# A change to a kernel

A Trainium2 kernel in Tile. Each change is traced through the code before it is run; then its result is given, and at the end why.

## The inputs

From the reference program:

~~~python
D_MODEL = 1024
BATCH = 1
SEQ = 1024
DEPTH = 2
GRID_W = 64
CTX_LEN = 256
N_MIXERS = 2
RET_HEADS = 4
RET_QK_DIM = D_MODEL // RET_HEADS
RET_V_DIM = 2 * D_MODEL // RET_HEADS
RET_CHUNK = 128
DECAY_EXP_FWD = 5.0
DECAY_EXP_BWD = 5.5
ROPE_BASE = 10000.0
CONV_WIDTH = 3
FFN_HIDDEN = -(-8 * D_MODEL // (3 * 256)) * 256
N_RET_LAYERS = (DEPTH + N_MIXERS - 1) // N_MIXERS
N_CONV_LAYERS = DEPTH // N_MIXERS
EPS = 1e-6
kernel_name = "hybrid_retention_shortconv_dit"
_drawn_inputs = setup_inputs
def setup_inputs(seed: int = 0) -> dict:
    key = jax.random.key(seed)
    ks = jax.random.split(key, 20)
    D, F = D_MODEL, FFN_HIDDEN
    nrm = jax.random.normal
    f32 = jnp.float32
    return {
        "x": nrm(ks[0], (BATCH, SEQ, D), f32),
        "c": nrm(ks[1], (BATCH, D), f32),
        "ctx": nrm(ks[2], (BATCH, CTX_LEN, D), f32),
        "c_ctx": nrm(ks[3], (D,), f32),
        "ada_w": nrm(ks[4], (DEPTH, D, 6 * D), f32) * (0.5 * D ** -0.5),
        "ada_b": nrm(ks[5], (DEPTH, 6 * D), f32) * 0.02,
        "norm_mix": 1.0 + 0.02 * nrm(ks[6], (DEPTH, D), f32),
        "norm_ffn": 1.0 + 0.02 * nrm(ks[7], (DEPTH, D), f32),
        "ret_w_qkvg": nrm(ks[8], (N_RET_LAYERS, D, 6 * D), f32) * D ** -0.5,
        "ret_w_o": nrm(ks[9], (N_RET_LAYERS, 2 * D, D), f32) * (2 * D) ** -0.5,
        "conv_w_in": nrm(ks[10], (N_CONV_LAYERS, D, 3 * D), f32) * D ** -0.5,
        "conv_w": nrm(ks[11], (N_CONV_LAYERS, CONV_WIDTH, D), f32) * CONV_WIDTH ** -0.5,
        "conv_w_out": nrm(ks[12], (N_CONV_LAYERS, D, D), f32) * D ** -0.5,
        "ffn_w1": nrm(ks[13], (DEPTH, D, F), f32) * D ** -0.5,
        "ffn_w3": nrm(ks[14], (DEPTH, D, F), f32) * D ** -0.5,
        "ffn_w2": nrm(ks[15], (DEPTH, F, D), f32) * F ** -0.5,
        "final_norm": 1.0 + 0.02 * nrm(ks[16], (D,), f32),
    }
def setup_inputs(seed=0):
    import zlib
    import numpy as np
    out = dict(_drawn_inputs(seed))
    spreads = {}
    factors = {'norm_mix': 3.885, 'norm_ffn': 6.457, 'final_norm': 2.85}
    for name, (base, spread) in spreads.items():
        noise = np.random.default_rng([zlib.crc32(name.encode()), seed]).standard_normal(out[name].shape)
        drawn = base * np.exp(spread * noise) if base else spread * noise
        out[name] = __import__('jax').numpy.asarray(drawn.astype(out[name].dtype))
    for name, factor in factors.items():
        out[name] = (out[name] * factor).astype(out[name].dtype)
    return out
~~~

## The kernel

This version passes the check below. Parts that the changes do not touch are left out, as marked.

~~~python
from collections import deque
from contextlib import ExitStack
import numpy as np
import concourse.bass as bass
import concourse.tile as tile
from concourse import mybir
from concourse._compat import with_exitstack
from concourse.masks import make_identity
F32 = mybir.dt.float32
F32R = mybir.dt.float32r
I32 = mybir.dt.int32
AF = mybir.ActivationFunctionType
ALU = mybir.AluOpType
P = 128
D = 1024
T = 1024
CTX = 256
TB = 512
NTB = T // TB
KT = D // P
HEADS = 4
DK = 256
DV = 512
NCH = T // P
NCX = CTX // P
FH = 2816
FT = FH // P
EPS = 1e-6
OT = HEADS * DV // P
ADA = ((0, 2), (0, 4), (0, 3), (0, 5), (1, 1), (1, 0), (1, 2), (1, 4), (1, 3), (1, 5))
C_ADAB = 0
C_NMIX = 96
C_NFFN = 112
C_FIN = 128
C_CONV = 136
N_COLS = 160
N_UNITS = 38
N_EXTRA = 6
N_TILES = 12
W_AHEAD = 8
G_AHEAD = 3
ADA_EARLY = 42
@with_exitstack
def hybrid_kernel(ctx: ExitStack, tc: tile.TileContext, a: dict):
    nc = tc.nc
    const = ctx.enter_context(tc.tile_pool(name="const", bufs=1))
    up = ctx.enter_context(tc.tile_pool(name="up", bufs=N_UNITS))
    tp = ctx.enter_context(tc.tile_pool(name="tp", bufs=N_TILES))
    sm = ctx.enter_context(tc.tile_pool(name="sm", bufs=4))
    dr = ctx.enter_context(tc.tile_pool(name="dr", bufs=1, space=bass.MemoryType.DRAM))
    pp = ctx.enter_context(
        tc.tile_pool(name="pp", bufs=8, space=bass.MemoryType.PSUM, reuse_waits="tile")
    )
    def unit():
        return up.tile([P, 2, 512], F32R, tag="u", name="u")
    def raw():
        return up.tile([P, 1024], F32, tag="u", name="raw")
    def ttile():
        return tp.tile([P, 512], F32, tag="t", name="tt")
    first_phase = ExitStack()
    extra = {"e": first_phase.enter_context(tc.tile_pool(name="ep", bufs=N_EXTRA))}
    def raw2():
        return extra["e"].tile([P, 1024], F32, tag="e", name="raw2")
    def next_phase():
        first_phase.close()
        extra["l"] = ctx.enter_context(tc.tile_pool(name="lp", bufs=2 * N_EXTRA))
    def ttile2():
        return extra["l"].tile([P, 512], F32, tag="l", name="t2")
    def bank():
        return pp.tile([P, 512], F32, tag="p", name="ps")
    cols = const.tile([P, N_COLS], F32, name="cols")
    nc.sync.dma_start(cols, a["cols"])
    cc = const.tile([P, KT, 2], F32, name="cc")
    nc.sync.dma_start(cc, a["cc"])
    sc = const.tile([P, KT, 2], F32, name="sc")
    nc.scalar.activation(sc, cc, AF.Silu)
    ident = const.tile([P, P], F32, name="ident")
    make_identity(nc, ident)
    ones = const.tile([P, P], F32, name="ones")
    nc.vector.memset(ones, 1.0)
    hooks = deque()
    def nothing():
        pass
    def unit_done(n=1):
        for _ in range(n):
            if hooks:
                work = hooks.popleft()
                work()
                if work is nothing:
                    return
    def flush():
        while hooks:
            hooks.popleft()()
    def split(dst_hi, dst_lo, src, eng=None):
        nc.scalar.copy(dst_hi, src)
        (eng or nc.vector).tensor_sub(dst_lo, src, dst_hi.bitcast(F32))
    def mm3(ps, w_hi, w_lo, x_hi, x_lo, first, last, group=True):
        kw = {} if group else {"skip_group_check": True}
        nc.tensor.matmul(ps, w_hi, x_lo, start=first, stop=False, **kw)
        nc.tensor.matmul(ps, w_lo, x_hi, start=False, stop=False, **kw)
        nc.tensor.matmul(ps, w_hi, x_hi, start=False, stop=last, **kw)
    def rsqrt(dst, v, n):
        s = sm.tile([P, 8], I32, tag="rs_i", name="rs_i")
# ... lines 104 to 109 left out
        for _ in range(3):
            u = sm.tile([P, 8], F32, tag="rs_u", name="rs_u")
# ... lines 112 to 118 left out
    def to_scale(s, gain):
        nc.vector.scalar_tensor_tensor(s, s, 1.0, gain, op0=ALU.add, op1=ALU.mult)
    def ada_raw(b):
        out = []
        for half in range(2):
            r = raw()
            nc.sync.dma_start(r, a["ada_w"][b, :, half * 1024 : (half + 1) * 1024])
            out += [r[:, k * 256 : (k + 1) * 256] for k in range(4)]
        return out
    mods = {k: const.tile([P, KT], F32, name=f"ada_{k[0]}_{k[1]}") for k in ADA}
    gains = {(0, 4): C_NFFN, (1, 1): C_NMIX + 8, (1, 4): C_NFFN + 8}
    c_row = const.tile([P, D], F32, name="c_row")
    ada_w, ada_sums = {}, {}
    def ada_load(t):
        if t < ADA_EARLY:
            r = raw()
            ada_w[t] = [r[:, :512], r[:, 512:]]
            nc.sync.dma_start(r, a["ada_t"][t])
        elif t < len(ADA) * KT:
            ada_w[t] = [ttile2(), ttile2()]
            for e in range(2):
                nc.sync.dma_start(ada_w[t][e], a["ada_t"][t][:, e * 512 : (e + 1) * 512])
    def ada_start():
        nc.sync.dma_start(c_row, a["c_row"].to_broadcast([P, D]))
        nc.scalar.activation(c_row, c_row, AF.Silu)
        ada_load(0)
        ada_load(1)
    def ada_next():
# ... lines 147 to 153 left out
        if ct == 0:
            ada_sums[i, n] = sm.tile([P, 2, KT], F32, tag="ada", name="ada")
# ... lines 156 to 169 left out
    def until(ready):
        while not ready():
            hooks.popleft()()
    def urgent(work):
        hooks.extendleft(reversed(work))
    def ada_both(i, chunk, mid=nothing):
# ... lines 176 to 194 left out
        out = const.tile([P, KT, 2], F32, name=f"adab_{i}_{chunk}")
# ... lines 196 to 200 left out
        return out
    def sq_add(acc, h, first, n=512, eng=nc.vector):
        if first:
            nc.scalar.activation(acc[:, :n], h, AF.Square)
        else:
            s = ttile()
            nc.scalar.activation(s[:, :n], h, AF.Square)
            eng.tensor_tensor(acc[:, :n], acc[:, :n], s[:, :n], op=ALU.add)
    def rstd(acc, nb, ps):
        for j in range(nb):
            nc.tensor.matmul(
                ps[:, j : j + 1], acc[:, j * P : (j + 1) * P], ones[:, 0:1],
                start=True, stop=True,
            )
        v = sm.tile([P, 8], F32, tag="rs_v", name="rs_v")
        nc.vector.tensor_scalar(
            v[:, :nb], ps[:, :nb], 1.0 / D, EPS, op0=ALU.mult, op1=ALU.add
        )
        y = sm.tile([P, 8], F32, tag="rs_y", name="rs_y")
        rsqrt(y[:, :nb], v[:, :nb], nb)
        return y
    def rstd_diag(acc, n):
        nb = n // P
        y = rstd(acc, nb, bank())
        dg = ttile()
        for j in range(nb):
            nc.vector.tensor_scalar(
                dg[:, j * P : (j + 1) * P], ident, y[:, j : j + 1], None, op0=ALU.mult
            )
        return dg
    def spread(dg, n):
        rb = bank()
        nc.tensor.matmul(rb[:, :n], ones, dg[:, :n], start=True, stop=True)
        return rb
    def modulated(dst_hi, dst_lo, h, s, sh, rb, n, eng=None):
        nc.vector.scalar_tensor_tensor(
            h, h, s, rb[:, :n], op0=ALU.mult, op1=ALU.mult
        )
        if eng is None:
            nc.scalar.activation(dst_hi, h, AF.Identity, bias=sh)
            nc.vector.scalar_tensor_tensor(
                dst_lo, h, sh, dst_hi.bitcast(F32), op0=ALU.add, op1=ALU.subtract
            )
        else:
            nc.scalar.activation(h, h, AF.Identity, bias=sh)
            split(dst_hi, dst_lo, h, eng)
    def load_raw(src, nk, alloc=raw):
        out = []
        for j in range(2):
            r = alloc()
            nc.sync.dma_start(r[:, : nk * P], src[:, j * nk * P : (j + 1) * nk * P])
            out.append(r)
        return out
# ... lines 254 to 256 left out
        def part(j, kt, n):
            if room[1] == 4:
                room[:] = unit(), 0
            u, used = room
            s = slice(used * P, (used + n) * P)
            split(u[:, 0, s], u[:, 1, s], raws[j][:, kt * P : (kt + n) * P])
            for k in range(n):
                c = slice((used + k) * P, (used + k + 1) * P)
                out[kt + k, j] = (u[:, 0, c], u[:, 1, c])
            room[1] += n
# ... lines 267 to 277 left out
    def load_pair(src, nk):
        out = {}
        for step in pair_steps(out, src, nk):
            step()
        return out
    def grouped(steps, n):
        def run(i):
            for step in steps[i : i + n]:
                step()
        return [lambda i=i: run(i) for i in range(0, len(steps), n)]
    def product(xs, w, nk, tb, j):
        ps = bank()
        for kt in range(nk):
            x = xs[kt, tb]
            mm3(ps, *w[kt, j], x[:, 0], x[:, 1], kt == 0, kt == nk - 1)
        return ps
    def linear(xs, nk, blocks, order, pops):
        ws = {}
        def weights(n):
            if n < len(blocks) and n not in ws:
                src = blocks[n][0]
                ws[n] = src if isinstance(src, dict) else load_pair(src, nk)
        weights(0)
        for tb in order:
# ... lines 302 to 308 left out
    def in_parts(src):
        u = unit()
        split(u[:, 0], u[:, 1], src)
        return u
    S_X = {1: (0, 0), 2: (1, 0), 3: (1, 1)}
    S_ALL = range(1, 8)
    S_AHEAD = 4
    def x_parts(xc, n, kt, t):
        u = unit()
        split(u[:, 0], u[:, 1], t)
        xc[n][kt] = u
    def x_sums(xc, b, kt):
        x11, x12, x21, x22 = (b[kt + 4 * i, j] for i in range(2) for j in range(2))
        def step(n, dst, p, q):
            nc.vector.tensor_sub(dst, p, q)
            x_parts(xc, n, kt, dst)
        def seven():
            nc.vector.tensor_sub(x21, x21, x12)
            step(7, x12, x12, x11)
# ... lines 328 to 332 left out
        }
    def winograd(xc, blocks, tail, alloc=raw, order=(0, 1), also=nothing):
        seq = [(0, 2), (0, 1)]
        for p in range(len(blocks)):
# ... lines 337 to 339 left out
        def load(p, j):
            if p < len(blocks):
                r = alloc()
                nc.sync.dma_start(r, blocks[p][0][:, j * 1024 : (j + 1) * 1024])
                raws[p] = [*raws.get(p, ()), r[:, :512], r[:, 512:]]
# ... lines 345 to 365 left out
        def loads():
            load(0, 0)
            load(0, 1)
        ahead = [loads] + [lambda i=i: weight(i) for i in range(S_AHEAD)]
        return ahead, lambda: winograd_products(xc, blocks, tail, seq, ws, weight, order, also)
    def winograd_products(xc, blocks, tail, seq, ws, weight, order, also):
        banks, m = {}, {}
        for i, (p, n) in enumerate(seq):
# ... lines 374 to 409 left out
    def spilled(name, *counts, shape=(P, 512)):
        if not counts:
            return dr.tile(list(shape), F32, name=name)
        return [spilled(f"{name}_{i}", *counts[1:], shape=shape) for i in range(counts[0])]
# ... lines 414 to 422 left out
    def piece(src):
        out = []
        for e in range(2):
            r = raw2()
            nc.sync.dma_start(r, src[:, e * 1024 : (e + 1) * 1024])
            out += [r[:, :512], r[:, 512:]]
        return out
# ... lines 430 to 433 left out
    acc = ttile()
    for kt, h in enumerate(ch):
# ... lines 436 to 442 left out
    def ctx_load(n):
        if n < 2 * len(ctx_blocks):
            c_raws[n] = piece(ctx_blocks[n // 2][n % 2])
    def ctx_weight(b, kt):
        if b < len(ctx_blocks):
            c_ws[b, kt] = in_parts(c_raws[2 * b + kt // 4][kt % 4])
    def middle():
        rb = spread(box["dg"], CTX)
        for kt, h in enumerate(ch):
            nc.vector.scalar_tensor_tensor(
                h, h, s1[:, kt, 1:2], rb[:, :CTX], op0=ALU.mult, op1=ALU.mult
            )
        ctx_load(0)
        ctx_load(1)
        for kt in range(4):
            ctx_weight(0, kt)
    sh1 = ada_both(0, 0, middle)
    ac = {}
    for kt, h in enumerate(ch):
# ... lines 462 to 472 left out
    def load_x(tb):
        for kt in range(KT):
            nc.sync.dma_start(xt[kt, tb], a["xT"][kt, tb])
    def x_hooks(tb):
        box = {}
        def sq(k2):
            if k2 == 0:
                box["acc"] = ttile()
            for kt in (2 * k2, 2 * k2 + 1):
                sq_add(box["acc"], xt[kt, tb], kt == 0, TB, nc.gpsimd)
        def diag():
            box["dg"] = rstd_diag(box["acc"], TB)
        def mod(k2):
            if k2 == 0:
                box["rb"] = spread(box["dg"], TB)
            for kt in (2 * k2, 2 * k2 + 1):
                h = xt[kt, tb]
                nc.vector.scalar_tensor_tensor(
                    h, h, s1[:, kt, 0:1], box["rb"], op0=ALU.mult, op1=ALU.mult
                )
                nc.scalar.activation(h, h, AF.Identity, bias=sh1[:, kt, 0:1])
# ... lines 494 to 498 left out
    def x_operand(n, kt):
        if n in S_X:
            i, j = S_X[n]
            x_parts(xc, n, kt, xt[kt + 4 * i, j])
            return
        if kt not in x_made:
            x_made[kt] = x_sums(xc, xt, kt)
        x_made[kt][n]()
    def operand_hooks(n):
        return [lambda kt=kt: x_operand(n, kt) for kt in range(4)]
    kdec = const.tile([P, HEADS, NCH + NCX, 2], F32, name="kdec")
    nc.scalar.dma_start(kdec, a["kdec"])
    odec = const.tile([P, HEADS, 2], F32, name="odec")
# ... lines 512 to 518 left out
    ss = [sm.tile([P, NCH], F32, name=f"ss{h}", bufs=1) for h in range(HEADS)]
    ys = [sm.tile([P, NCH], F32, name=f"ys{h}", bufs=1) for h in range(HEADS)]
    def chunk(n, d):
        return NCH + n if n < NCX else (n - NCX if d == 0 else NCH + NCX - 1 - n)
    def get(key, src):
        if key not in loaded:
            t = ttile2() if key[0] in roomy else ttile()
            nc.sync.dma_start(t, src)
            loaded[key] = t
    def load_update(h, n, d):
        c = chunk(n, d)
        get(("k", h, c // 2, d), k_d[h][c // 2])
        get(("v", h, c), v_d[h][c])
    def load_read(h, n, d):
        c = chunk(n, d)
        for m in range(2):
            get(("q", h, c // 4, m), q_d[h][m][c // 4])
        if d == 0:
            get(("s", h, c // 4), s_d[h][c // 4])
            get(("v", h, c), v_d[h][c])
    def value(h, c):
        if (h, c) not in vs:
            v = loaded["v", h, c]
            t = unit()
            nc.scalar.copy(t[:, 0], v)
            nc.gpsimd.tensor_sub(t[:, 1], v, t[:, 0].bitcast(F32))
            vs[h, c] = t
    def prepare_update(h, n, d):
        c = chunk(n, d)
        k = loaded["k", h, c // 2, d][:, (c % 2) * DK : (c % 2 + 1) * DK]
        kd = kdec[:, h, c, d : d + 1]
        pool, tag = (up, "u") if h == 0 and n <= NCX else (tp, "t")
        t = pool.tile([P, 2, DK], F32R, tag=tag, name="kh")
        nc.scalar.activation(t[:, 0], k, AF.Copy, scale=kd)
        nc.vector.scalar_tensor_tensor(
            t[:, 1], k, kd, t[:, 0].bitcast(F32), op0=ALU.mult, op1=ALU.subtract
        )
        kh[h, n, d] = t
        value(h, c)
    def prepare_read(h, n, d):
        if d == 0:
            value(h, chunk(n, d))
    def prepare_queries(h, n, d):
        c = chunk(n, d)
        if (h, c // 4) not in qh:
            qh[h, c // 4] = []
            for m in range(2):
                t = unit()
                split(t[:, 0], t[:, 1], loaded["q", h, c // 4, m])
                qh[h, c // 4].append(t)
        if d == 0 and (h, c // 4) not in sh:
            t = unit()
            split(t[:, 0], t[:, 1], loaded["s", h, c // 4])
            sh[h, c // 4] = t
# ... lines 573 to 596 left out
        t0 = slice((c % 4) * P, (c % 4 + 1) * P)
# ... lines 598 to 615 left out
        nc.scalar.activation(sq, o, AF.Square, accum_out=ss[h][:, c : c + 1])
    def rms(h):
        vv = sm.tile([P, 8], F32, tag="rs_v", name="rs_v")
        nc.vector.tensor_scalar(vv, ss[h], 1.0 / DV, EPS, op0=ALU.mult, op1=ALU.add)
        rsqrt(ys[h], vv, NCH)
    def gate(h, c):
        if c < NCH:
            gt = ttile()
            nc.sync.dma_start(gt, g_d[h][c])
            gates[h, c] = gt
# ... lines 626 to 639 left out
    def o_finish():
        while o_late:
            o_late.pop()()
# ... lines 643 to 651 left out
        def part(*k):
            return o_parts[p, *k, c4 // 2]
        def store(dst, src):
            if c4 % 2:
                nc.gpsimd.dma_start(dst[:, c4 - 1 : c4 + 1].rearrange("p c x -> p (c x)"), src)
# ... lines 657 to 681 left out
    def ahead(i, on_read, on_update, d):
        if i < len(seq):
            if seq[i][0] is not None:
                on_read(*seq[i][0], d)
            for u in seq[i][1]:
                on_update(*u, d)
    roomy = ["v", "k"]
    def start():
        for i in range(3):
            for d in range(2):
                ahead(i, load_read, load_update, d)
        for d in range(2):
            ahead(0, prepare_read, prepare_update, d)
        roomy.remove("k")
    def no_update(h, n, d):
        pass
    def ctx_out(b, t, ps):
        out = ttile()
        nc.scalar.copy(out, ps)
        if b >= 2:
            nc.scalar.dma_start(v_d[b - 2][NCH + t], out)
            return
        for e in range(2):
            nc.scalar.dma_start(
                k_d[2 * b + e][NCH // 2][:, t * DK : (t + 1) * DK], out[:, e * DK : (e + 1) * DK]
            )
# ... lines 708 to 711 left out
        for kt in range(4, KT):
# ... lines 713 to 729 left out
    T_ORDER = (2, 1, 5, 6, 7, 4, 3)
    T_PIECE = {2: ("12",), 1: ("11",), 5: ("21", "22")}
    def by_tokens(blocks):
        seq = [(p, n) for p in range(len(blocks)) for n in T_ORDER]
        raws, ws = {}, {}
        def load_piece(p, name):
            raws[p, name] = piece(blocks[p][0][int(name[0]) - 1, int(name[1]) - 1])
        def load(i):
            if i < len(seq):
                p, n = seq[i]
                for name in T_PIECE.get(n, ()):
                    load_piece(p, name)
            if 2 <= i < len(seq) + 2 and seq[i - 2][1] == 6:
                load_piece(seq[i - 2][0], "12")
        def weight(i, kt):
            if i < len(seq):
                p, n = seq[i]
                wa, wb, wc, wd = (
                    raws[p, k][kt] if (p, k) in raws else None for k in ("11", "12", "21", "22")
                )
                src = {1: wa, 2: wb, 3: wb, 4: wd, 5: wc, 6: wc}.get(n)
# ... lines 751 to 760 left out
        def loads():
            load(0)
            load(1)
        ahead = [loads] + [lambda kt=kt: weight(0, kt) for kt in range(4)]
        return ahead, lambda at={}: by_tokens_products(blocks, seq, ws, load, weight, at)
    def by_tokens_products(blocks, seq, ws, load, weight, at):
        banks, m = {}, {}
        for i, (p, n) in enumerate(seq):
            if i in at:
                at[i]()
            load(i + 2)
            until(lambda: len(xc[n]) == 4 and len(ws) >= 4)
            consume = blocks[p][1]
            w = [ws.pop((i, kt)) for kt in range(4)]
            for t in range(4):
                weight(i + 1, t)
                first = n in (1, 2, 5)
                where = {2: "b", 5: "c", 3: "c"}.get(n, "a"), t
                if first:
                    banks[where] = bank()
                ps = banks[where]
                for kt in range(4):
                    x = xc[n][kt][:, :, t * P : (t + 1) * P]
                    mm3(
                        ps, x[:, 0], x[:, 1], w[kt][:, 0], w[kt][:, 1],
                        first and kt == 0, kt == 3, False,
                    )
                if n in (2, 6, 7):
                    m[n, t] = ttile()
                    nc.scalar.copy(m[n, t], ps)
                if n in (1, 3):
                    r = m.pop((2 if n == 1 else 6, t))
                    nc.vector.tensor_add(r, r, ps)
                    consume(0, t if n == 1 else 4 + t, r, True)
                if n == 7:
                    r = m.pop((7, t))
                    nc.vector.tensor_add(r, r, banks["c", t])
                    consume(1, 4 + t, r, True)
                if n == 4:
                    consume(1, t, ps, False)
                unit_done()
                if t % 2:
                    blocks[p][2]()
    def turned(h, c0, k2):
        ps = bank()
        for e in range(2):
            for m in range(2):
                o = e * DK + m * P
                nc.tensor.transpose(ps[:, o : o + P], k2[m][:, e * P : (e + 1) * P], ident)
        t = ttile()
        nc.scalar.copy(t, ps)
        nc.scalar.dma_start(k_d[h][c0 // 2], t)
    def scores(h, tb, qs, ks):
        ps = bank()
        for c in range(4):
            o = c * P
# ... lines 817 to 822 left out
        nc.vector.tensor_tensor(
            t.rearrange("p (c i) -> p c i", c=4), ps.rearrange("p (c i) -> p c i", c=4),
            mask[:, h].unsqueeze(1).to_broadcast([P, 4, P]), op=ALU.mult,
        )
        nc.scalar.dma_start(s_d[h][tb], t)
    rope = {}
    def load_rope():
        rope["t"] = [raw(), raw()]
        for e in range(2):
            nc.scalar.dma_start(rope["t"][e], a["rope"][:, e])
        mask_t = ttile()
        nc.scalar.dma_start(mask_t, a["mask"])
        rope["mask"] = mask_t.rearrange("p (h i) -> p h i", h=HEADS)
    def rotary(alloc, done):
        early = {}
        def consume(j, tb, ps, own):
            if tb not in early:
                early[tb] = ps
                return
            cos, sin = (r[:, tb * TB : (tb + 1) * TB] for r in rope["t"])
            x = early.pop(tb)
            first, other = (sin, cos) if j == 0 else (cos, sin)
            r, c = alloc(), ttile()
            out = [r[:, :TB], r[:, TB:]]
            nc.gpsimd.tensor_tensor(out[0], x, first, op=ALU.mult)
            nc.gpsimd.tensor_tensor(x, x, other, op=ALU.mult)
            nc.vector.tensor_tensor(c, ps, sin if j else cos, op=ALU.mult)
            nc.vector.tensor_tensor(out[1], ps, cos if j else sin, op=ALU.mult)
            def sums():
                if j:
                    nc.vector.tensor_sub(out[0], out[0], c)
                else:
                    nc.vector.tensor_sub(out[0], c, out[0])
                nc.vector.tensor_add(out[1], out[1], x)
                done(tb, out)
            urgent([nothing, sums])
# ... lines 859 to 861 left out
        def queries(tb, out):
            qs[tb] = out
            for m in range(2):
                nc.scalar.dma_start(q_d[h][m][tb], out[m])
        def keys(tb, ks):
            def both():
                for e in range(2):
                    turned(h, tb * 4 + e * 2, [k[:, e * 2 * P : (e + 1) * 2 * P] for k in ks])
            hooks.extend([lambda: scores(h, tb, qs[tb], ks), both])
# ... lines 871 to 874 left out
    def valued(p):
        def consume(j, c, ps, own):
            t = ps
            if not own:
                t = ttile()
                nc.scalar.copy(t, ps)
            nc.scalar.dma_start(v_d[2 * p + j][c], t)
        return consume
    def gated(p):
        def consume(j, c, ps, own):
            t = ps if own else ttile()
            nc.scalar.activation(t, ps, AF.Silu)
            nc.scalar.dma_start(g_d[2 * p + j][c], t)
        return consume
# ... lines 889 to 898 left out
    qk_ahead, qk_products = winograd(
        xc, [x for h in range(HEADS) for x in head_blocks(h)], (S_AHEAD + 1, lambda: urgent(g_ahead)), raw2
    )
    g_ahead, g_products = by_tokens([(a["w_g"][p], gated(p), ada_next) for p in range(2)])
    last = 2 * len(T_ORDER) - 1
    def close():
        next_phase()
        start()
    ctx_layer(v_ahead)
    hooks.append(ada_start)
    v_products({last - 1: load_rope, last: lambda: urgent(qk_ahead)})
    mask = rope["mask"]
    qk_products()
    rope.clear()
    g_products({last: close})
    H = {}
    D_OUT = {1: (0, 0), 5: (1, 1), 6: (0, 1), 3: (0, 1), 7: (1, 1), 2: (0, 0), 4: (1, 0)}
    D_AHEAD = 3
    D_LOADS = 3
    def down(src, nh, w, gate, residual, order, consume, then=(), last=False):
        seq = [(n, i) for n in (1, 5, 6, 3, 7, 4, 2) for i in range(nh)]
        wr, ws, xl, xs, accs = {}, {}, {}, {}, {}
        def w_load(k, half):
            if k not in wr:
                wr[k] = raw()
            c = slice(half * 512, (half + 1) * 512)
            nc.sync.dma_start(wr[k][:, c], w[k][:, c])
        loaded = [0]
        def x_loads(end, must=False):
            while loaded[0] < min(end, len(seq)):
                m = loaded[0]
                if src(*seq[m]) is None:
                    if not must:
                        return
                    until(lambda: src(*seq[m]) is not None)
                xl[m] = ttile()
                dst, x = xl[m], src(*seq[m])
                if len(x.shape) == 3:
                    dst = dst.rearrange("p (c t) -> p c t", c=4)
                nc.sync.dma_start(dst, x)
                loaded[0] += 1
        def operands(m):
            x_loads(m + 1, True)
            x_loads(m + 1 + D_LOADS)
            if m >= len(seq):
                return
            n, i = seq[m]
            xs[m] = in_parts(xl.pop(m))
            wa, wc = wr[i][:, :512], wr[i][:, 512:]
            if n != 1:
                wb, wd = wr[nh + i][:, :512], wr[nh + i][:, 512:]
            if n == 5:
                nc.vector.tensor_add(wc, wc, wd)
            elif n == 6:
                nc.vector.tensor_sub(wc, wc, wa)
            if n in (3, 7):
                t = ttile()
                nc.vector.tensor_sub(t, wb if n == 3 else wd, wc)
            else:
                t = wa if n == 1 else {5: wc, 6: wc, 2: wb, 4: wd}[n]
            ws[m] = in_parts(t)
        def load_h(n):
            j, r = D_OUT[n]
            for kt in range(4 * j, 4 * j + 4):
                H[kt, order[r]] = ttile() if n == 1 else ttile2()
                nc.sync.dma_start(H[kt, order[r]], residual(kt, order[r]))
        def norm_steps(tb):
            box = {}
            def diag():
                box["dg"] = rstd_diag(accs[tb], TB)
            def bank_of(i, step):
                if i == 0:
                    box["rb"] = spread(box["dg"], TB)
                step(box["rb"])
            return [diag, nothing] + [lambda i=i, f=f: bank_of(i, f) for i, f in enumerate(consume(tb))]
        def complete(kt, tb):
            h = H[kt, tb]
            new = tb not in accs
            if new:
                accs[tb] = ttile()
            sq_add(accs[tb], h, new)
            if not last:
                nc.scalar.dma_start(h_d[kt][tb], h)
        ahead = [lambda i=i: w_load(i, 0) for i in range(nh)]
        ahead[3:3] = [lambda: x_loads(D_LOADS)]
        ahead += [lambda m=m: operands(m) for m in range(D_AHEAD)]
        def step(ps, c, w, x, first, end):
            k = slice(c * P, (c + 1) * P)
            mm3(ps, w[:, 0, k], w[:, 1, k], x[:, 0], x[:, 1], first, end, False)
        def run():
            banks, kept = {}, []
            def finished(n, c, ps):
                j, r = D_OUT[n]
                kt, tb = 4 * j + c, order[r]
                h = H[kt, tb]
                nc.vector.scalar_tensor_tensor(
                    h, ps, gate[:, kt : kt + 1], h, op0=ALU.mult, op1=ALU.add
                )
                if n in (3, 7, 2, 4):
                    complete(kt, tb)
            for m, (n, i) in enumerate(seq):
                which = "A" if n in (1, 6, 7, 4) else "B"
                if i == 0:
                    if n in (1, 5, 6, 7):
                        load_h({1: 1, 5: 5, 6: 6, 7: 4}[n])
                    if n == 5:
                        until(lambda: src(2, nh - 1) is not None)
                    if n in (1, 5, 2):
                        banks[which] = [bank() for _ in range(4)]
                    if n == 4:
                        hooks.extend(then[:1])
                        hooks.extend(norm_steps(order[1]))
                        hooks.extend(then[1:])
                    if n == 2 and last:
                        hooks.extend(
                            f for kt in range(4, KT)
                            for f in (lambda kt=kt: result_tile(kt), lambda kt=kt: result_turn(kt))
                        )
                if n == 1:
                    w_load(i, 1)
                    w_load(nh + i, 1)
                if n == 6:
                    w_load(nh + i, 0)
                until(lambda: m in ws)
                operands(m + D_AHEAD)
                w, x = ws.pop(m), xs.pop(m)
                held = last and n == 2
                if held:
                    kept.append((w, x))
                for c in range(3 if held else 4):
                    step(banks[which][c], c, w, x, n in (1, 5, 2) and i == 0, i == nh - 1)
                if i == nh - 1:
                    for c in range(3 if held else 4):
                        finished(n, c, banks[which][c])
                unit_done(2 if n in (1, 2, 4) or nh == 4 else 1)
            if last:
                flush()
                for kt in range(3):
                    result_tile(kt)
                for i, (w, x) in enumerate(kept):
                    step(banks["B"][3], 3, w, x, i == 0, i == nh - 1)
                    if i >= nh - 6 and i % 2:
                        result_turn((i - nh + 6) // 2, range(3))
                finished(2, 3, banks["B"][3])
                result_tile(3)
                result_turn(3, range(3))
                result_end(accs[order[0]])
            else:
                hooks.extend(norm_steps(order[0]))
        return ahead, run
    def h_of(kt, tb):
        return h_d[kt][tb]
    def x_steps(n_pairs):
        parts, have = {}, set()
        def put(n, pr, t):
            (nc.scalar if n < 4 else nc.gpsimd).dma_start(x_d[n - 1][pr], t)
            have.add((n, pr))
        def take(pr, i, j, t):
            parts[pr, i, j] = t
            if (i, j) != (0, 1):
                put({(0, 0): 1, (1, 0): 2, (1, 1): 3}[i, j], pr, t)
            if all((pr, i, j) in parts for i in range(2) for j in range(2)):
                x11, x12, x21, x22 = (parts.pop((pr, i, j)) for i in range(2) for j in range(2))
                t2, t4 = [], []
                def one():
                    nc.vector.tensor_sub(x12, x12, x11)
                    put(5, pr, x12)
                    t2.append(ttile2())
                    nc.vector.tensor_sub(t2[0], x22, x12)
                    put(6, pr, t2[0])
                def two():
                    nc.vector.tensor_sub(x11, t2[0], x11)
                    put(7, pr, x11)
                    t4.append(ttile2())
                    nc.vector.tensor_sub(t4[0], x21, t2[0])
                    put(4, pr, t4[0])
                hooks.extend([nothing] * (4 if pr == 0 else 0) + [one, two])
        return take, lambda n, pr: x_d[n - 1][pr] if (n, pr) in have else None
    def modulator(xs, s, sh):
        def one(kt, tb, rb):
            x = unit()
            modulated(
                x[:, 0], x[:, 1], H[kt, tb], s[:, kt : kt + 1], sh[:, kt : kt + 1], rb, TB,
                nc.vector,
            )
            xs[kt, tb] = x
        return lambda tb: [lambda rb, kt=kt: one(kt, tb, rb) for kt in range(KT)]
    def up_layer(xs, w_plain, blocks, n_plain, tail, order, also=nothing):
        tiles = {(kt, r): H[kt, tb] for kt in range(KT) for r, tb in enumerate(order)}
        xc = {n: {} for n in S_ALL}
        sums = [x_sums(xc, tiles, kt) for kt in range(4)]
        ahead, products = winograd(
            xc, blocks[n_plain:], (7, lambda: hooks.extend(tail)), raw, order, also
        )
        hooks.extend(ahead[:3])
# ... lines 1094 to 1096 left out
        plain = [(w_plain, blocks[0][1])] + blocks[1:n_plain]
        linear(xs, KT, plain, order, 4)
        for n, (i, j) in S_X.items():
            xc[n].update({kt: xs[kt + 4 * i, order[j]] for kt in range(4)})
        products()
        flush()
    def ffn(i, xs, w_plain, consume, order, then=(), last=False):
        sv = {}
        take, src = x_steps(FT // 2)
        def pair(pr):
            def act(j, tb, ps, own):
                t = ps if own else ttile()
                nc.scalar.activation(t, ps, AF.Silu)
                sv[pr, j, tb] = t
            def mul(j, tb, ps, own):
                t = sv.pop((pr, j, tb))
                nc.vector.tensor_tensor(t, t, ps, op=ALU.mult)
                take(pr, j, order.index(tb), t)
            return [(a["w1"][i, pr], act), (a["w3"][i, pr], mul)]
        count = iter(range(10**6))
        def also():
            n = next(count)
            if i == 0 and n == 12:
                ada_load(ADA_EARLY)
                ada_load(ADA_EARLY + 1)
            elif n > 12 and n % 3 == 0:
                ada_next()
        ahead, run = down(
            src, FT // 2, a["w2"][i], mods[i, 5], h_of, order, consume, then, last
        )
        blocks = [x for pr in range(FT // 2) for x in pair(pr)]
        up_layer(xs, w_plain, blocks, 2, grouped(ahead, 3), order, also)
        run()
    def result(tb):
        def one(kt, rb):
            t = ttile()
            nc.vector.scalar_tensor_tensor(
                t, H[kt, tb], cols[:, C_FIN + kt : C_FIN + kt + 1], rb,
                op0=ALU.mult, op1=ALU.mult,
            )
            nc.sync.dma_start(a["outT"][kt * P : (kt + 1) * P], t)
        return [lambda rb, kt=kt: one(kt, rb) for kt in range(KT)]
    r_tiles, r_banks = {}, {}
    half = KT // 2
    def result_turn(kt, tts=range(4)):
        for tt in tts:
            k = tt, kt // half
            if k not in r_banks:
                r_banks[k] = bank()
            o = kt % half * P
            nc.tensor.transpose(
                r_banks[k][:, o : o + P], r_tiles[kt][:, tt * P : (tt + 1) * P], ident
            )
    def result_tile(kt):
        r_tiles[kt] = ttile()
        nc.scalar.activation(
            r_tiles[kt], H[kt, 1], AF.Copy, scale=cols[:, C_FIN + kt : C_FIN + kt + 1]
        )
    def result_end(acc):
        ps = r_banks[3, 0] = bank()
        y = rstd(acc, 4, ps)
        for kt in range(4):
            result_turn(kt, (3,))
        for e in (1, 0):
            for tt in range(4):
                r = ttile()
                ps = r_banks[tt, e]
                if tt % 2:
                    nc.scalar.activation(r, ps, AF.Copy, scale=y[:, tt : tt + 1])
                else:
                    nc.vector.tensor_scalar(r, ps, y[:, tt : tt + 1], None, op0=ALU.mult)
                nc.sync.dma_start(a["out"][tt * P : (tt + 1) * P, e * 512 : (e + 1) * 512], r)
    o_ready = set()
    def o_src(n, i):
        p, b = i // 4, i % 4
        k, tb = S_X.get(n, (0 if n == 5 else 1, 0))
        if 2 * p + k not in o_ready:
            return None
        src = og_d[2 * p + k][tb] if n in S_X else os_d[{5: 0, 6: 1, 7: 2, 4: 3}[n]][p]
        return src[:, :, b * P : (b + 1) * P]
    fx, w_plain = {}, {}
    o_ahead, o_run = down(
        o_src, OT // 2, a["w_o"], mods[0, 2], lambda kt, tb: a["xT"][kt, tb], (0, 1),
        modulator(fx, mods[0, 4], mods[0, 3]),
        grouped(pair_steps(w_plain, a["w1"][0, 0], KT), 2),
    )
    for i, (r, _) in enumerate(seq):
        for d in range(2):
            ahead(i, read, update, d)
# ... lines 1186 to 1188 left out
            unit_done(2 if i > 2 * NCH else 1)
            if i == len(seq) - W_AHEAD and d == 0:
                hooks.extend(grouped(o_ahead, 4))
        if r is not None and r[1] == steps - 1:
            h = r[0]
            rms(h)
# ... lines 1195 to 1205 left out
    def conv_tap(k, ft):
        o = C_CONV + k * 8 + ft
        return cols[:, o : o + 1]
    cx = {}
    def conv_blocks(pr):
        def gates_c(j, tb, ps, own):
            t = ps
            if not own:
                t = ttile()
                nc.scalar.copy(t, ps)
            cx[pr, j, tb] = t
        def gated_x(j, tb, ps, own):
            t = cx[pr, j, tb]
            nc.vector.tensor_tensor(t, t, ps, op=ALU.mult)
        held = []
        def conv(j, tb, ps, own):
            if (j, tb) == (0, 0):
                held.append(ps)
                return
            if held:
                conv_one(0, 0, held.pop())
            conv_one(j, tb, ps)
        def conv_one(j, tb, ps):
            ft = pr + 4 * j
            y = ttile()
            x, other = cx[pr, j, tb], cx[pr, j, 1 - tb]
            nc.scalar.activation(y, x, AF.Copy, scale=conv_tap(1, ft))
            pieces = [(0, y[:, 1:], x[:, : TB - 1]), (2, y[:, : TB - 1], x[:, 1:])]
            if tb == 0:
                pieces.append((2, y[:, TB - 1 :], other[:, :1]))
            else:
                pieces.append((0, y[:, :1], other[:, TB - 1 :]))
            for k, dst, src in pieces:
                nc.vector.scalar_tensor_tensor(
                    dst, src, conv_tap(k, ft), dst, op0=ALU.mult, op1=ALU.add
                )
            nc.vector.tensor_tensor(y, y, ps, op=ALU.mult)
            take(pr, j, tb, y)
        return [
# ... lines 1245 to 1258 left out
def _constants():
# ... lines 1260 to 1262 left out
    ang = np.concatenate(
        [pos.astype(np.float32)[None] * freqs[:, None] for pos in (tok // 64, tok % 64)]
    ).astype(np.float64)
    rope = np.stack([np.cos(ang), np.sin(ang)], axis=1)
    h = np.arange(HEADS)
    lf = np.log1p(-np.exp2(-5.0 - h)).astype(np.float32).astype(np.float64)
    lb = np.log1p(-np.exp2(-5.5 - h)).astype(np.float32).astype(np.float64)
    scale = DK**-0.5
    p = np.arange(P)
    kdec = np.zeros((P, HEADS, NCH + NCX, 2), np.float64)
    for c in range(NCH):
        i = (c * P + p)[:, None]
        kdec[:, :, c, 0] = np.exp(-(i + 1) * lf) * scale
        kdec[:, :, c, 1] = np.exp((i - T) * lb) * scale
    for c in range(NCX):
        i = (c * P + p)[:, None]
        kdec[:, :, NCH + c, 0] = np.exp((CTX - 1 - i) * lf) * scale
        kdec[:, :, NCH + c, 1] = np.exp(i * lb) * scale
    odec = np.stack([np.exp((p[:, None] + 1) * lf), np.exp((P - p[:, None]) * lb)], axis=2)
    j, i = p[:, None, None], p[None, None, :]
    both = np.where(j < i, 1.0, np.where(j == i, 2.0, np.exp((j - i) * (lf + lb)[None, :, None])))
    mask = both * np.exp(-(j + 1) * lf[None, :, None]) * scale
    return {
        "rope": rope.astype(np.float32),
# ... lines 1287 to 1290 left out
def _blocks(w, nk):
    return w.reshape(nk, P, -1, 2, P).transpose(2, 1, 3, 0, 4).reshape(-1, P, nk * 256)
def _col(v):
    return v.reshape(-1, KT, P).transpose(2, 0, 1).reshape(P, -1)
def _layout(i):
# ... lines 1296 to 1299 left out
    def pieces(x):
        x = x.reshape(2, 4, P, -1, 2, 512).transpose(3, 4, 0, 2, 1, 5)
        return x.reshape(-1, 2, 2, P, 2048)
    def rows(w):
        return w.reshape(-1, P, w.shape[-1])
    def paired(w):
        x = w.reshape(D, 2, -1, P).transpose(0, 2, 1, 3).reshape(D, -1)
        return _blocks(x, KT)
    heads = i["ret_w_o"][0].reshape(HEADS, DV, D)
    arrays = {
        "xT": i["x"][0].reshape(NTB, TB, KT, P).transpose(2, 0, 3, 1),
        "cxT": i["ctx"][0].reshape(CTX, KT // 2, 2, P).transpose(1, 3, 2, 0)
        .reshape(KT // 2, P, 2 * CTX),
        "cc": np.stack([_col(i["c"][0]), _col(i["c_ctx"])], axis=2),
        "cols": np.concatenate(
            [_col(i["ada_b"]), _col(i["norm_mix"]), _col(i["norm_ffn"]), _col(i["final_norm"]),
             _col(i["conv_w"][0])], axis=1,
# ... lines 1317 to 1336 left out
def kernel(**inputs):
    import concourse.bacc as bacc
    from concourse.bass_utils import run_bass_kernel_spmd
    given = _layout({k: np.asarray(v) for k, v in inputs.items()})
    nc = bacc.Bacc("TRN2", target_bir_lowering=False, num_devices=1)
    arrays, aps = {}, {}
    for name, v in given.items():
        arrays[f"in_{name}"] = v
        aps[name] = nc.dram_tensor(
            f"in_{name}", v.shape, mybir.dt.from_np(v.dtype), kind="ExternalInput"
        ).ap()
    aps["outT"] = nc.dram_tensor("out_T", (D, TB), F32, kind="ExternalOutput").ap()
    aps["out"] = nc.dram_tensor("out", (T - TB, D), F32, kind="ExternalOutput").ap()
# ... lines 1350 to 1355 left out
~~~

## The check

Each version is built for the chip and then run in the instruction-level simulator with its race detector on. The run must end, and the outputs must be finite and agree with the reference within bounds. A version can fail by a data race, a semaphore race, a deadlock, NaN or inf, wrong values, a read of memory that it has not written, or a refusal by the build. The simulator fills memory that was never written with NaN and refuses most reads of bytes that still belong to an earlier tile. Tile gives a tile its slot at its first write; tiles of one tag take their slots in the order in which the code first writes them, while other ready work may be reordered; a deadlock over slots is found when the kernel is built. The race detector takes semaphore waits and drains, with what follows from them, as order. Queue order serves between TensorE's matmuls and transposes, except in the row-tile case below; on another engine it does not order a compute instruction's write after an earlier compute instruction's read, whatever the distance. It also counts as data races, when nothing orders them, two engines on one PSUM bank and 32-partition quadrant, reads included; two matmuls from different row tiles of one tiling mode into one bank and quadrant; and two Pool instructions in which different Q7 cores both read or both write the same 16 partitions, the cores being counted from each operand's start partition. A wait on an engine's compute instruction covers its earlier compute instructions. Most reads of SBUF or PSUM bytes last written under another tensor's name are refused, padding included.

## Change 1, to the kernel above

~~~diff
--- before.py
+++ after.py
@@ -914,6 +914,8 @@
     H = {}
     D_OUT = {1: (0, 0), 5: (1, 1), 6: (0, 1), 3: (0, 1), 7: (1, 1), 2: (0, 0), 4: (1, 0)}
     D_AHEAD = 3
+    TOKENS = slice(0, TB)
+    LATER = slice(0, TB // 2), slice(TB // 2, TB)
     D_LOADS = 3
     def down(src, nh, w, gate, residual, order, consume, then=(), last=False):
         seq = [(n, i) for n in (1, 5, 6, 3, 7, 4, 2) for i in range(nh)]
@@ -971,31 +973,34 @@
                     box["rb"] = spread(box["dg"], TB)
                 step(box["rb"])
             return [diag, nothing] + [lambda i=i, f=f: bank_of(i, f) for i, f in enumerate(consume(tb))]
-        def complete(kt, tb):
+        def complete(kt, tb, t):
             h = H[kt, tb]
-            new = tb not in accs
-            if new:
+            if tb not in accs:
                 accs[tb] = ttile()
-            sq_add(accs[tb], h, new)
+                nc.scalar.activation(accs[tb], h, AF.Square)
+            else:
+                sq_add(accs[tb][:, t], h[:, t], False, t.stop - t.start)
             if not last:
                 nc.scalar.dma_start(h_d[kt][tb], h)
         ahead = [lambda i=i: w_load(i, 0) for i in range(nh)]
         ahead[3:3] = [lambda: x_loads(D_LOADS)]
         ahead += [lambda m=m: operands(m) for m in range(D_AHEAD)]
-        def step(ps, c, w, x, first, end):
+        def step(ps, c, w, x, t, first, end):
             k = slice(c * P, (c + 1) * P)
-            mm3(ps, w[:, 0, k], w[:, 1, k], x[:, 0], x[:, 1], first, end, False)
+            mm3(ps[:, t], w[:, 0, k], w[:, 1, k], x[:, 0, t], x[:, 1, t], first, end, False)
         def run():
             banks, kept = {}, []
-            def finished(n, c, ps):
+            def finished(n, c, ps, t):
                 j, r = D_OUT[n]
                 kt, tb = 4 * j + c, order[r]
-                h = H[kt, tb]
+                h, ps = H[kt, tb][:, t], ps[:, t]
                 nc.vector.scalar_tensor_tensor(
                     h, ps, gate[:, kt : kt + 1], h, op0=ALU.mult, op1=ALU.add
                 )
                 if n in (3, 7, 2, 4):
-                    complete(kt, tb)
+                    complete(kt, tb, t)
+                if last and n in (2, 4):
+                    result_tile(kt, t)
             for m, (n, i) in enumerate(seq):
                 which = "A" if n in (1, 6, 7, 4) else "B"
                 if i == 0:
@@ -1011,8 +1016,7 @@
                         hooks.extend(then[1:])
                     if n == 2 and last:
                         hooks.extend(
-                            f for kt in range(4, KT)
-                            for f in (lambda kt=kt: result_tile(kt), lambda kt=kt: result_turn(kt))
+                            lambda kt=kt: result_turn(kt, LATER[0]) for kt in range(4, KT)
                         )
                 if n == 1:
                     w_load(i, 1)
@@ -1022,27 +1026,38 @@
                 until(lambda: m in ws)
                 operands(m + D_AHEAD)
                 w, x = ws.pop(m), xs.pop(m)
-                held = last and n == 2
-                if held:
+                t = TOKENS
+                if last and n == 2:
                     kept.append((w, x))
-                for c in range(3 if held else 4):
-                    step(banks[which][c], c, w, x, n in (1, 5, 2) and i == 0, i == nh - 1)
+                    t = LATER[0]
+                for c in range(4):
+                    step(banks[which][c], c, w, x, t, n in (1, 5, 2) and i == 0, i == nh - 1)
                 if i == nh - 1:
-                    for c in range(3 if held else 4):
-                        finished(n, c, banks[which][c])
+                    for c in range(4):
+                        finished(n, c, banks[which][c], t)
                 unit_done(2 if n in (1, 2, 4) or nh == 4 else 1)
             if last:
                 flush()
-                for kt in range(3):
-                    result_tile(kt)
-                for i, (w, x) in enumerate(kept):
-                    step(banks["B"][3], 3, w, x, i == 0, i == nh - 1)
-                    if i >= nh - 6 and i % 2:
-                        result_turn((i - nh + 6) // 2, range(3))
-                finished(2, 3, banks["B"][3])
-                result_tile(3)
-                result_turn(3, range(3))
-                result_end(accs[order[0]])
+                acc = accs[order[0]]
+                for c in range(4):
+                    ps = bank()
+                    for i, (w, x) in enumerate(kept):
+                        step(ps, c, w, x, LATER[1], i == 0, i == nh - 1)
+                    finished(2, c, ps, LATER[1])
+                    if c == 0:
+                        for kt in range(4):
+                            result_turn(kt, LATER[0])
+                        y = result_norm(acc, LATER[0])
+                    if c == 1:
+                        result_end(y, LATER[0])
+                        for kt in range(4, KT):
+                            result_turn(kt, LATER[1])
+                    if c > 1:
+                        result_turn(c - 2, LATER[1])
+                y = result_norm(acc, LATER[1])
+                for c in (2, 3):
+                    result_turn(c, LATER[1])
+                result_end(y, LATER[1])
             else:
                 hooks.extend(norm_steps(order[0]))
         return ahead, run
@@ -1136,35 +1151,32 @@
             )
             nc.sync.dma_start(a["outT"][kt * P : (kt + 1) * P], t)
         return [lambda rb, kt=kt: one(kt, rb) for kt in range(KT)]
-    r_tiles, r_banks = {}, {}
+    r_banks = {}
     half = KT // 2
-    def result_turn(kt, tts=range(4)):
-        for tt in tts:
+    def result_turn(kt, t):
+        for tt in range(t.start // P, t.stop // P):
             k = tt, kt // half
             if k not in r_banks:
                 r_banks[k] = bank()
             o = kt % half * P
             nc.tensor.transpose(
-                r_banks[k][:, o : o + P], r_tiles[kt][:, tt * P : (tt + 1) * P], ident
+                r_banks[k][:, o : o + P], H[kt, 1][:, tt * P : (tt + 1) * P], ident
             )
-    def result_tile(kt):
-        r_tiles[kt] = ttile()
-        nc.scalar.activation(
-            r_tiles[kt], H[kt, 1], AF.Copy, scale=cols[:, C_FIN + kt : C_FIN + kt + 1]
-        )
-    def result_end(acc):
-        ps = r_banks[3, 0] = bank()
-        y = rstd(acc, 4, ps)
-        for kt in range(4):
-            result_turn(kt, (3,))
+    def result_tile(kt, t):
+        h = H[kt, 1][:, t]
+        nc.scalar.activation(h, h, AF.Copy, scale=cols[:, C_FIN + kt : C_FIN + kt + 1])
+    def result_norm(acc, t):
+        return rstd(acc[:, t], (t.stop - t.start) // P, bank())
+    def result_end(y, t):
+        t0 = t.start // P
         for e in (1, 0):
-            for tt in range(4):
+            for tt in range(t0, t.stop // P):
                 r = ttile()
-                ps = r_banks[tt, e]
+                ps, f = r_banks.pop((tt, e)), y[:, tt - t0 : tt - t0 + 1]
                 if tt % 2:
-                    nc.scalar.activation(r, ps, AF.Copy, scale=y[:, tt : tt + 1])
+                    nc.scalar.activation(r, ps, AF.Copy, scale=f)
                 else:
-                    nc.vector.tensor_scalar(r, ps, y[:, tt : tt + 1], None, op0=ALU.mult)
+                    nc.vector.tensor_scalar(r, ps, f, None, op0=ALU.mult)
                 nc.sync.dma_start(a["out"][tt * P : (tt + 1) * P, e * 512 : (e + 1) * 512], r)
     o_ready = set()
     def o_src(n, i):
~~~

### Trace

1. The diff, hunk by hunk.
 - `TOKENS = slice(0, 512)` and `LATER` = slices 0:256 and 256:512 are added.
 - `complete` takes a slice `t`. The first square fills the whole of `accs[tb]` (tag "t"); later ones add over `t`.
 - `step` slices the PSUM output and both halves of x by `t`. `finished` slices H and ps by `t`, and for the last layer calls `result_tile(kt, t)` when n is 2 or 4.
 - The n == 2 hooks become four `result_turn(kt, LATER[0])` calls, kt 4 to 7.
 - In the last n == 2 pass all four c run over tokens 0:256. The tail runs tokens 256:512, one fresh bank per c, with turns, norms and ends interleaved.
 - `r_tiles` disappears. `result_tile` scales H in place, `result_norm` computes two columns, and `result_end` pops banks for two token blocks.

2. Names and argument order. `result_norm`, `result_end`, `result_turn` and `result_tile` are defined after `down`, but only `run` with `last` calls them, and that flag comes through `ffn`. The `down` call that gives `o_run` leaves `last` False. `y` is set at c == 0 before c == 1 uses it. Every printed call of `step`, `finished` and `complete` has the new argument. Closed.

3. Is the accumulator's first write complete? The order of n is 1, 5, 6, 3, 7, 4, 2. For `order[1]` the first `complete` is n=3, c=0, with `t` = TOKENS. For `order[0]` it is n=4, c=0, also TOKENS, and n=4 has finished that whole H tile. So `nc.scalar.activation(accs[tb], h, AF.Square)` reads 512 final columns. With n=2, `sq_add(accs[tb][:, t], h[:, t], False, 256)` uses `acc[:, :256]` of the slice and `s[:, :256]`, both the right widths. All eight kt enter each half once: n=4 gives kt 4..7 whole, n=2 gives kt 0..3 in halves. In the non-last case `t` is always TOKENS and the arithmetic is the former one.

4. Does scaling H in place destroy a value still needed? `result_tile` runs only in the last layer for n 4 and 2, where r = 0, so it touches H[kt, order[0]]. The old tail read `H[kt, 1]` beside `accs[order[0]]`, so order[0] is 1 there. H[4..7, 1] receives its only product at n=4; H[0..3, 1] receives n=1 and then n=2. In `finished` the update comes first, the square second, the scaling third. At n=2 the half 0:256 is scaled while 256:512 stays raw until the tail's `finished(2, c, ps, LATER[1])`. Each element is scaled once. `result(tb)` reads the other tokens, tb = 0, which are never scaled here. The last layer also skips the `h_d` store. The write after the Square read, and the transposes after the write, are accesses to one tile, which Tile orders. In-place ScalarE work with a [P,1] scale is legal: the Trainium skill's ScalarE page gives scale as a per-partition pointer operand.

5. Matmul halves and PSUM bits. At n=2 the first matmul writes `ps[:, 0:256]` of a new B bank with start. The Trainium skill's PSUM page says that the first flag clears bits over the whole 2 KiB bank; can that harm another group? The other half is never used in that bank: the tail takes `ps = bank()` and writes only 256:512, again with start at i=0. There is one group per bank. For i = 0, 5 and 10 of nh = 11, three products accumulate and start is true only at i = 0. Reads cover exactly the written half. Output widths of 256 fp32 fit a bank.

6. Are kept operands still live? `kept` holds 11 pairs, 22 of the 38 "u" slots, as before; the tail merely reads them four times. `operands` makes nothing beyond `len(seq)`, so no new unit is requested after n=2. The raws feeding n=2 are released as they are split, unaffected by the change.

7. PSUM slots, eight. During n=2: four B banks, r_banks (0,1) and (1,1), so 6; rb of the other half's norm is used in n=4, and the diag bank is released before rb is first written. A's four are read by n=4's `finished` before B is first written. After `flush`, rb is finished and B is finished.
 - Tail, c=0: two r_banks plus ps = 3; after its `finished`, (0,0) and (1,0) make 4 r_banks, and the norm bank makes 5.
 - c=1: a ps beside the four; then `result_end` pops all four, and (2,1), (3,1) are taken.
 - c=2: (2,0), (3,0) are added beside ps; c=3 adds only ps. The last norm makes at most 6.
No first write waits on a later reader; the deadlock question closes.

8. Are r_banks fully written before reading, with final data? (0,1) and (1,1): kt 4..7 through hooks appended at n=2, i=0, after n=4's scaling, and drained before `flush`. (0,0), (1,0): kt 0..3 at c=0, after n=2's first half was scaled. (2,1), (3,1): kt 4..7 at c=1, scaled whole at n=4. (2,0), (3,0): kt=0 at c=2, kt=1 at c=3, kt 2 and 3 after the loop; each second half was scaled in an earlier `finished`. Offsets 0, 128, 256, 384 fill each bank's 512 columns.

9. Norms and output rows. `rstd(acc[:, 0:256], 2, bank())` runs at c=0, when the first half holds all eight kt; the tail's square for c=0 touches only 256:512. The second norm follows c=3. `y[:, tt - t0]` gives columns 0, 1 for tt 0, 1 and again for tt 2, 3, matching blocks j of the sliced accumulator. Two blocks is a width that `rstd_diag(acc, CTX)` implies already; `rsqrt`'s inner lines are partly omitted. The first `y` is last read at c=1, before the second; "rs_y" has four slots. Output rows tt*128 cover 0..511 once per column half.

10. Slots of "t" and "l". H[0..3, 1] occupies four "t" slots, now to the end; previously eight copies were also drawn from that pool. At the tail: 4 H, 1 acc, one short-lived square, and r tiles freed by their stores, under 12. H[4..7, 1] stays in the 12-slot "l" pool, with three groups of four and no later `ttile2` in the last layer.

11. Bank collisions. ScalarE reads odd tt and VectorE even tt, in separate banks, after the transposes into the same tile. `result_norm` now has its own bank, rather than sharing one with a transposed result. Tile orders accesses to one bank's tile. Nothing open.

12. Weighing: no fault was found. The riskiest new access is the in-place scaling of H half by half while the other half awaits its product. It is closed by the `t` slices in `finished` and by the order update, square, scale. Left over is only the small doubt of omitted lines. The forecast is a pass.

Verdict before the run: it passes the check (chance of passing: 90 in 100).

### Result

The version passed the check. It also gave the right result on a Trainium2 chip.

## Why change 1 passed

A near version deadlocked:

~~~text
DeadlockException: Deadlock detected!
Tile tt_21888 (needed by I-21889, InstActivation from kernel.py::207) is waiting for a slot of tag 't' of pool 'tp' (bufs=12); all of that tag's slots are held by tt_20075, tt_20077, tt_20079, tt_20081, tt_21643, tt_21645, tt_21651, tt_21657, tt_21663, tt_21873, tt_21879, tt_21885.
If the tiles on a line above must be live at the same time, raise bufs= for their tag or give some of them another tag.
  line 1366, in kernel: with tile.TileContext(nc) as tc:
~~~

From that version to this one:

~~~diff
--- before.py
+++ after.py
@@ -1152,5 +1152,5 @@
             nc.sync.dma_start(a["outT"][kt * P : (kt + 1) * P], t)
         return [lambda rb, kt=kt: one(kt, rb) for kt in range(KT)]
-    r_tiles, r_banks = {}, {}
+    r_banks = {}
     half = KT // 2
     def result_turn(kt, t):
@@ -1161,13 +1161,9 @@
             o = kt % half * P
             nc.tensor.transpose(
-                r_banks[k][:, o : o + P], r_tiles[kt][:, tt * P : (tt + 1) * P], ident
+                r_banks[k][:, o : o + P], H[kt, 1][:, tt * P : (tt + 1) * P], ident
             )
     def result_tile(kt, t):
-        if kt not in r_tiles:
-            r_tiles[kt] = ttile()
-        nc.scalar.activation(
-            r_tiles[kt][:, t], H[kt, 1][:, t], AF.Copy,
-            scale=cols[:, C_FIN + kt : C_FIN + kt + 1],
-        )
+        h = H[kt, 1][:, t]
+        nc.scalar.activation(h, h, AF.Copy, scale=cols[:, C_FIN + kt : C_FIN + kt + 1])
     def result_norm(acc, t):
         return rstd(acc[:, t], (t.stop - t.start) // P, bank())
~~~

The easiest place to break was the count of tag `t` slots in pool `tp`, `bufs=12`. What keeps it right is `h = H[kt, 1][:, t]` followed by `nc.scalar.activation(h, h, AF.Copy, ...)`: the scaled result takes no new slot.

The near version wrote `r_tiles[kt] = ttile()` for each kt. Its message lists twelve holders. By spacing of the names they are likely `H[0..3, 1]` (tt_20075 to tt_20081), the accumulator tt_21643, four result tiles from n=4 (tt_21645, tt_21651, tt_21657, tt_21663) and three from n=2 (tt_21873, tt_21879, tt_21885): 4 + 1 + 4 + 3 = 12. The refused tt_21888, needed by an InstActivation, is then likely the scratch square in `sq_add` for the fourth c.

None of the twelve can be released there. The H tiles still await `finished(2, c, ps, LATER[1])`, the accumulator awaits later squares, and the result tiles await `result_turn(..., LATER[1])`. In the passing version the same point holds 4 + 1 and the square, 6 of 12. The rule comes from the message: all of a tag's slots were held by live tiles.

The trace in hindsight. Step 10 decided it: it places "4 H, 1 acc, one short-lived square" in the 12 slots and sees that eight copies no longer come from that pool. Step 12 ranked the in-place half-by-half scaling as riskiest, which step 4 closes by the order update, square, scale; the near run shows the slot count was the narrow place. Step 10 did not list the `xl` and norm tiles that pass through the same tag earlier; the build settles that they fit. Step 9 leaned on omitted lines for `rsqrt` and for the `rstd_diag` call with `CTX`; the right values settle that doubt.

To carry over. When a tail is split into passes that each touch part of a tile, count every tile of the tag that now stays live until the last pass, scratch included, against `bufs`; scaling in place is safe only if each part gets its last raw read before it is scaled.
